# A change to a kernel

A Trainium2 kernel in raw Bass. Each change is traced through the code before it is run; then its result is given, and at the end why.

## The inputs

From the reference program:

~~~python
D_MODEL = 1024
BATCH = 1
SEQ = 256
DEPTH = 2
HEAD_DIM = 64
DIL_PATTERNS = ((128, 1), (512, 4), (2048, 16))
DIL_HEADS_PER_GROUP = 4
DIL_HEADS = len(DIL_PATTERNS) * DIL_HEADS_PER_GROUP
DIL_QBLOCK = 64
NA_HEADS = 8
GRID_W = 64
NA_ROWS_MAX = 8
NA_COLS = 16
NA_QCOLS = 16
D_FF = 2816
ROPE_THETA = 10000.0
RMS_EPS = 1e-6
NEG_INF = -1e30
DIL_QKV = 3 * DIL_HEADS * HEAD_DIM
NA_QKV = 3 * NA_HEADS * HEAD_DIM
IN_WIDTH = DIL_QKV + NA_QKV + 2 * D_MODEL
kernel_name = 'hybrid_dilated_neighbourhood_macaron'
_drawn_inputs = setup_inputs
def setup_inputs(seed: int = 0) -> dict:
    key = jax.random.key(seed)
    ks = jax.random.split(key, 14)
    f32 = jnp.float32
    def normal(k, shape, scale):
        return jax.random.normal(k, shape, f32) * scale
    def gain(k, shape):
        return 1.0 + 0.05 * jax.random.normal(k, shape, f32)
    return {
        'x': normal(ks[0], (BATCH, SEQ, D_MODEL), 1.0),
        'ffn1_norm': gain(ks[1], (DEPTH, D_MODEL)),
        'ffn1_w_up': normal(ks[2], (DEPTH, D_MODEL, 2 * D_FF), D_MODEL ** -0.5),
        'ffn1_w_down': normal(ks[3], (DEPTH, D_FF, D_MODEL), D_FF ** -0.5),
        'mix_norm': gain(ks[4], (DEPTH, D_MODEL)),
        'w_in': normal(ks[5], (DEPTH, D_MODEL, IN_WIDTH), D_MODEL ** -0.5),
        'na_rel_bias': normal(ks[6], (DEPTH, NA_HEADS, 2 * NA_ROWS_MAX - 1, 2 * NA_COLS - 1), 0.1),
        'w_branch_a': normal(ks[7], (DEPTH, DIL_HEADS_PER_GROUP * HEAD_DIM, D_MODEL), (DIL_HEADS_PER_GROUP * HEAD_DIM) ** -0.5),
        'w_branch_b': normal(ks[8], (DEPTH, NA_HEADS * HEAD_DIM, D_MODEL), (NA_HEADS * HEAD_DIM) ** -0.5),
        'w_out': normal(ks[9], (DEPTH, D_MODEL, D_MODEL), D_MODEL ** -0.5),
        'ffn2_norm': gain(ks[10], (DEPTH, D_MODEL)),
        'ffn2_w_up': normal(ks[11], (DEPTH, D_MODEL, 2 * D_FF), D_MODEL ** -0.5),
        'ffn2_w_down': normal(ks[12], (DEPTH, D_FF, D_MODEL), D_FF ** -0.5),
        'final_norm': gain(ks[13], (D_MODEL,)),
    }
def setup_inputs(seed=0):
    import zlib
    import numpy as np
    out = dict(_drawn_inputs(seed))
    spreads = {}
    factors = {'mix_norm': 3.63, 'na_rel_bias': 3.984}
    for name, (base, spread) in spreads.items():
        noise = np.random.default_rng([zlib.crc32(name.encode()), seed]).standard_normal(out[name].shape)
        drawn = base * np.exp(spread * noise) if base else spread * noise
        out[name] = jnp.asarray(drawn.astype(out[name].dtype))
    for name, factor in factors.items():
        out[name] = (out[name] * factor).astype(out[name].dtype)
    return out
~~~

## The kernel

This version passes the check below. Parts that the changes do not touch are left out, as marked.

~~~python
from contextlib import ExitStack
import concourse.bass as bass
import numpy as np
from concourse import mybir
ALU = mybir.AluOpType
ACT = mybir.ActivationFunctionType
F32 = mybir.dt.float32
F32R = mybir.dt.float32r
BF16 = mybir.dt.bfloat16
P = 128
SEQ = 256
TT = SEQ // P
D = 1024
KT = D // P
DEPTH = 2
D_FF = 2816
HD = 64
HALF = HD // 2
DIL_PATTERNS = ((128, 1), (512, 4), (2048, 16))
GROUPS = len(DIL_PATTERNS)
GROUP_HEADS = 4
DIL_HEADS = GROUPS * GROUP_HEADS
NA_HEADS = 8
HEADS = DIL_HEADS + NA_HEADS
GRID_W = 64
NA_COLS = 16
REL_ROWS, REL_COLS = 15, 31
DIL_W = DIL_HEADS * HD
STRIDE = DIL_PATTERNS[1][1]
RUN = SEQ // STRIDE
assert all(d % STRIDE == 0 for _, d in DIL_PATTERNS[1:]) and P % RUN == 0
NA_W = NA_HEADS * HD
NA_AT = 3 * DIL_W
GATE_AT = NA_AT + 3 * NA_W
EPS = 1e-6
NEG_INF = -1e30
NB = 512
GAP = 1920
UNIT = 2048
RING = 3
FC = 256
CHUNKS = D_FF // FC
F_UNITS = 3 * CHUNKS
M_UNITS = 30
L_UNITS = 2 * F_UNITS + M_UNITS
F1_AT, M_AT, F2_AT = 0, F_UNITS, F_UNITS + M_UNITS
assert F_UNITS % RING == 0 and M_UNITS % RING == 0
PHASES = 3
PAIRS = HEADS // 2
DIL_PAIRS = DIL_HEADS // 2
NA_BLOCKS = GRID_W // NA_COLS
NA_KCOLS = 2 * NA_COLS
ROWS_N = SEQ // GRID_W
NA_KEYS = ROWS_N * NA_KCOLS
NA_Q = SEQ // NA_BLOCKS
QUARTER = P // 4
REL_SPAN = 2 * ROWS_N - 1
STRIP = (REL_SPAN - 1) * REL_COLS + NA_KCOLS + NA_COLS
NA_KINDS = 3
KIND = (0, 1, 1, 2)
assert NA_COLS * NA_HEADS == P and NA_KEYS == P and 2 * NA_Q == P and NA_BLOCKS == 2 * TT
V_AT, VC_AT, NQ_AT, G_AT, BA_AT, BB_AT, O_AT = 6, 8, 9, 15, 23, 24, 26
PROJ_CHUNKS = 12
QK_CHUNKS = (0, 1, 2, 5, 6)
Y_AT = 22
C_MASK = 0
C_BLOCK = C_MASK + TT * SEQ
C_NAMASK = C_BLOCK + (GROUPS - 1) * P
C_COS = C_NAMASK + GRID_W
C_SIN = C_COS + TT * HALF
C_IDENT = C_SIN + TT * HALF
C_ALL = C_IDENT + P
def chunk_steps(i):
    if i < 4:
        return (2 * i, 2 * i + 1)
    if i == 4:
        return (VC_AT,)
    return (NQ_AT + 2 * (i - 5), NQ_AT + 2 * (i - 5) + 1)
def step_chunk(m):
    for i in range(PROJ_CHUNKS):
        if m in chunk_steps(i):
            return i, chunk_steps(i).index(m)
    return None, 0
SCORES_AT = {9: (0,), 10: (1,), 11: (2, 3), 13: (4, 5), 16: (6, 7), 18: (8, 9)}
TURN_AT = {10: 0, 11: 1, 12: 2, 14: 4, 17: 6, 19: 8}
TURN_MID = {12: 3, 14: 5, 17: 7, 19: 9}
VALUES_AT = {12: (1,), 13: (2, 3), 16: (4, 5), 18: (6, 7), 20: (8, 9)}
VALUES_MID = {10: (0,)}
MIX_AT = 19
def first_of(p):
    return p if p < 2 else p // 2 * 2
def end_of(p):
    return p + 1 if p < 2 else p // 2 * 2 + 2
def build(nc, x_in, gains, w_up, w_down, w_in, rel_bias, w_a, w_b, w_out, consts, out):
    bias_rows = nc.dram_tensor("bias_rows", [DEPTH, P, NA_HEADS, TT, NA_KEYS], F32, kind="Internal").ap()
    bias_strips = nc.dram_tensor("bias_strips", [DEPTH, P, STRIP], F32, kind="Internal").ap()
    bias_kinds = nc.dram_tensor("bias_kinds", [P, NA_KINDS, DEPTH, REL_SPAN * NA_KCOLS], F32, kind="Internal").ap()
    v_rows = nc.dram_tensor("v_rows", [DEPTH, SEQ, NA_W], F32, kind="Internal").ap()
    with ExitStack() as ctx:
        def sb(name, shape, dt=F32):
            return ctx.enter_context(nc.sbuf_tensor(name, shape, dt))
        def sem(name):
            return ctx.enter_context(nc.semaphore(name))
        sb("gap", [P, GAP // 4])
        raw = [sb(f"raw{i}", [P, UNIT]) for i in range(RING)]
        w_hi = [sb(f"w_hi{i}", [P, UNIT], F32R) for i in range(RING)]
# ... lines 107 to 138 left out
        gainT = sb("gainT", [P, DEPTH * PHASES * KT])
        na_mask = sb("na_mask", [P, NA_KINDS, NA_KCOLS])
        a_hi = a_both[:, :, 0, :]
        a_lo = a_both[:, :, 1, :]
# ... lines 143 to 146 left out
        flat_probs = probs[:, :, :, :].rearrange("p a t k -> p (a t k)")
        def blocks(flat, i):
            return flat[:, i * NB:(i + 1) * NB].rearrange("p (b s) -> p b s", b=2)
        u_low, u_sum, tanh_u, v_low = (blocks(flat_gates, 4 + i) for i in range(4))
# ... lines 151 to 165 left out
        banks = [ctx.enter_context(nc.psum_tensor(f"banks{i}", [P, 2, NB], F32)) for i in range(4)]
        bank = [banks[i // 2][:, i % 2, :] for i in range(8)]
        U_BANKS, V_BANKS = banks[0], banks[1]
        TR = (2, 3, 4, 6)
        ROWS = 7
        ACC = ((4, 5), (6, 7))
        PROJ = ((0, 1), (4, 5))
        SC = (6, 7)
        PT, OB = 2, 3
        YT = (6, 7, 2)
        BANK_A = ((0, 1), (6, 7))
        BANK_B = ((4, 2), (5, 3))
        MT = (0, 1)
# ... lines 179 to 182 left out
        gain_loaded = sem("gain_loaded")
        gain_rows_loaded = sem("gain_rows_loaded")
        gain_turned = sem("gain_turned")
        gainT_ready = sem("gainT_ready")
        bias_spread = [sem(f"bias_spread{l}") for l in range(DEPTH)]
        strips_written = sem("strips_written")
        na_mask_loaded = sem("na_mask_loaded")
        kinds_loaded = sem("kinds_loaded")
        kinds_masked = sem("kinds_masked")
        kinds_written = sem("kinds_written")
        v_written = sem("v_written")
        v_near_loaded = sem("v_near_loaded")
        bias_loaded = sem("bias_loaded")
        raw_arrived = [sem(f"raw_arrived{i}") for i in range(RING)]
        hi_done = sem("hi_done")
        first_arrived = sem("first_arrived")
        part_arrived = [sem(f"part_arrived{h}") for h in range(4)]
        part_hi = sem("part_hi")
        part_lo = sem("part_lo")
        lo_done = sem("lo_done")
        split_free = sem("split_free")
        x_updated = sem("x_updated")
        xg_ready = sem("xg_ready")
        xT_done = sem("xT_done")
        xT_hi = sem("xT_hi")
        xT_lo = sem("xT_lo")
        squares_done = sem("squares_done")
        pool_chain = sem("pool_chain")
        end_mean = sem("end_mean")
        numbers_set = sem("numbers_set")
        rstd_ready = sem("rstd_ready")
        rows_turned = sem("rows_turned")
        rows_ready = sem("rows_ready")
        u_low_done = sem("u_low_done")
        u_read = sem("u_read")
        u_scaled = sem("u_scaled")
        tanh_done = sem("tanh_done")
# ... lines 220 to 262 left out
        GROUP4 = ((0, 0), (1, 0), (0, 1), (1, 1))
        GROUP_END = ((0, 0), (0, 1), (1, 0), (1, 1))
        LAST = DEPTH * PHASES
        def groups(ph):
            return GROUP_END if ph == LAST else GROUP4
        def residues(rows):
            return rows.rearrange("(j r) d -> r j d", r=STRIDE)
        def stream_part(tile, r):
            at = r * RUN % P
            return tile[at:at + RUN, r * RUN // P, :]
        def yT_parts(yT, j):
            src = bank[YT[j]][:, :].rearrange("p (f s) -> p f s", f=2)
            if j == 0:
                return [(yT[:, 0:2, :], src)]
            return [(by_residue(yT[:, 2 * j + f, :]), by_block(src[:, f, :])) for f in range(2)]
        def keys(h):
            return SEQ if h < GROUP_HEADS else P
        def head_part(flat, h, t):
            at = h % 4 * SEQ + t * P
            return flat[:, at:at + P]
        def score_at(h, t):
            return t * SEQ if h < GROUP_HEADS else h // 2 % 2 * SEQ + t * P
        def probs_part(h, t):
            return probs[:, h % 2, t, :] if h < GROUP_HEADS else head_part(flat_probs, h, t)
        def product_at(h, t):
            return ((h // 2 % 2 if h >= GROUP_HEADS else 0) * 2 * TT + h % 2 * TT + t) * HD
        def turned_bank(h):
            if keys(h) == SEQ:
                return bank[PT + h % 2][:, 0:SEQ * TT]
            return bank[PT][:, h % 2 * SEQ:(h % 2 + 1) * SEQ]
        def first_key_col(c):
            return min(max(c * NA_COLS - NA_COLS // 2, 0), GRID_W - NA_KCOLS)
        def by_block(flat):
            return flat.rearrange("p (c g s) -> p g c s", c=NA_BLOCKS, s=NA_COLS // STRIDE)
        def by_residue(flat):
            return flat.rearrange("p (g c s) -> p g c s", c=NA_BLOCKS, s=NA_COLS // STRIDE)
        def unit_used(eng, l, at, u, c=None):
            n = l * L_UNITS + at + u + 1 + RING
            eng.wait_ge(split_free, n if c is None else n + c * 3)
        def load_x(eng, g):
            t, n = GROUP4[g]
            runs = x[:, t, n * NB:(n + 1) * NB]
            for i in range(P // RUN):
                r = t * (P // RUN) + i
                eng.dma_start(runs[i * RUN:(i + 1) * RUN, :], residues(x_in)[r, :, n * NB:(n + 1) * NB]).then_inc(x_loaded[g], 16)
        def x_ready(eng, ph, g):
            if ph == 0:
                eng.wait_ge(x_loaded[g], 16 * P // RUN)
            else:
                eng.wait_ge(x_updated, (ph - 1) * 4 + g + 1)
# ... lines 313 to 315 left out
            def unit(n, slot, parts):
                sp.wait_ge(lo_done, n + 1)
                for dst, src in parts(raw[slot]):
                    sp.dma_start(dst, src).then_inc(raw_arrived[slot], 16)
            def up_unit(f, l, c, a):
                src = w_up[f].rearrange("l (k p) n -> l p k n", p=P)
                def parts(place):
                    to = place[:, :].rearrange("p (k n) -> p k n", n=FC)
                    for h in range(2):
                        cols = src[:, :, 4 * h:4 * h + 4, a * D_FF:(a + 1) * D_FF]
                        yield to[:, 4 * h:4 * h + 4, :], cols[l, :, :, bass.ts(c, FC)]
                return parts
            def rows_unit(w, l, k0):
                src = w.rearrange("l (k p) n -> l p k n", p=P)
                def parts(place):
                    for j in range(2):
                        yield place[:, j * D:(j + 1) * D], src[l, :, k0 + j, :]
                return parts
            def down_unit(f, l, c):
                rows = w_down[f].rearrange("l (k p) n -> l k p n", p=P)
                def parts(place):
                    for j in range(2):
                        yield place[:, j * D:(j + 1) * D], rows[l, c * 2 + j, :, :]
                return parts
            def cols_unit(l, c0, a):
                src = w_in.rearrange("l (k p) n -> l p k n", p=P)
                def parts(place):
                    to = place[:, :].rearrange("p (k n) -> p k n", n=NB)
                    for j in range(2):
                        k = 4 * a + 2 * j
                        yield to[:, 2 * j:2 * j + 2, :], src[l, :, k:k + 2, c0:c0 + NB]
                return parts
            def qk_unit(l, g, a):
                src = w_in.rearrange("l (k p) n -> l p k n", p=P)
                w = GROUP_HEADS * HD
                def parts(place):
                    to = place[:, :].rearrange("p (k n) -> p k n", n=NB)
                    for j in range(2):
                        c0 = j * DIL_W + g * w
                        yield to[:, :, j * w:(j + 1) * w], src[l, :, 4 * a:4 * a + 4, c0:c0 + w]
                return parts
            def last_v_unit(l):
                src = w_in.rearrange("l (k p) n -> l p k n", p=P)
                c0 = 2 * DIL_W + NB
                def parts(place):
                    to = place[:, :].rearrange("p (k n) -> p k n", n=DIL_W - NB)
                    for j in range(2):
                        yield to[:, 4 * j:4 * j + 4, :], src[l, :, 4 * j:4 * j + 4, c0:NA_AT]
                return parts
            def first_part(a, h):
                src = w_up[0].rearrange("l (k p) n -> l p k n", p=P)
                to = raw[a][:, :].rearrange("p (k n) -> p k n", n=FC)
                for k in (4 * h, 4 * h + 2):
                    arrived = first_arrived if (a, k) == (0, 0) else part_arrived[2 * a + h]
                    sp.dma_start(to[:, k:k + 2, :], src[0, :, k:k + 2, a * D_FF:a * D_FF + FC]).then_inc(arrived, 16)
            def feed_forward(f, l, at):
                n0 = l * L_UNITS + at
                if n0 > 0:
                    unit(n0, 0, up_unit(f, l, 0, 0))
                    unit(n0 + 1, 1, up_unit(f, l, 0, 1))
                with sp.Fori(1, CHUNKS) as c:
                    unit(n0 + c * 3 - 1, 2, up_unit(f, l, c, 0))
                    unit(n0 + c * 3, 0, up_unit(f, l, c, 1))
                    unit(n0 + c * 3 + 1, 1, down_unit(f, l, c - 1))
                unit(n0 + F_UNITS - 1, 2, down_unit(f, l, CHUNKS - 1))
# ... lines 381 to 425 left out
        def _(pool):
            for tile, number in ((minus_half, -0.5), (eps4, 4 * EPS)):
                pool.memset(tile, number).then_inc(numbers_set, 1)
            def norm_factors(ph):
                pool.wait_ge(squares_done, ph * 4 + 4)
                pool.tensor_tensor(mean_sq4, half_sums[:, 0, :], half_sums[:, 1, :], ALU.add).then_inc(pool_chain, 1)
                pool.wait_ge(pool_chain, ph * 4 + 1)
                pool.tensor_tensor(mean_sq4, mean_sq4, eps4, ALU.add).then_inc(pool_chain, 1)
                pool.wait_ge(pool_chain, ph * 4 + 2)
                pool.tensor_tensor(half_rstd, mean_sq4, minus_half, ALU.pow).then_inc(pool_chain, 1)
                pool.wait_ge(pool_chain, ph * 4 + 3)
                pool.tensor_tensor(rstd, half_rstd, half_rstd, ALU.add).then_inc(pool_chain, 1)
                pool.wait_ge(pool_chain, ph * 4 + 4)
                pool.tensor_tensor(half_rstd2, rstd, half_rstd, ALU.mult).then_inc(rstd_ready, 1)
            pool.wait_ge(numbers_set, 2)
            norm_factors(0)
# ... lines 442 to 461 left out
            for i in range(NA_KINDS):
                part = kinds[:, i, :, :, :].rearrange("p l d k -> p (l d) k")
                more = na_mask[:, i, :].unsqueeze(1).to_broadcast([P, DEPTH * REL_SPAN, NA_KCOLS])
                pool.tensor_tensor(part, part, more, ALU.add).then_inc(kinds_masked, 1)
            pool.wait_ge(kinds_masked, NA_KINDS)
            pool.dma_start(bias_kinds.rearrange("p i l y -> p (i l y)"),
# ... lines 468 to 482 left out
            for l in range(DEPTH):
# ... lines 484 to 494 left out
                wts = mix_d[:, :, :].rearrange("p g j -> p (g j)").unsqueeze(2).to_broadcast([P, DIL_HEADS * TT, HD])
                pool.tensor_tensor(oh, oh, wts, ALU.mult).then_inc(mix_part, 1)
                pool.wait_ge(mix_part, l * 2 + 1)
                og = [o_dil[:, g * GROUP_HEADS:(g + 1) * GROUP_HEADS, :, :] for g in range(GROUPS)]
# ... lines 499 to 509 left out
        def _(act):
# ... lines 511 to 514 left out
            def hi(l, at, u, c=None):
                slot = (at + u) % RING
                n = l * L_UNITS + at + u
                turn = l * (L_UNITS // RING) + (at + u) // RING + 1
                if c is not None:
                    n = n + c * 3
                    turn = turn + c
                act.wait_ge(raw_arrived[slot], (turn if slot == 2 else turn - 1) * 32)
                act.wait_ge(split_free, n + 1)
                act.activation(w_hi[slot][:, :], raw[slot][:, :], ACT.Copy).then_inc(hi_done, 1)
            def transposed_hi(ph, g):
                t, n = GROUP4[g]
                act.wait_ge(xT_done, ph * 4 + g + 1)
                for j in range(4):
                    k = 4 * n + j
                    upper = act.activation(a_hi[:, k, t * P:(t + 1) * P], bank[TR[g]][:, j * P:(j + 1) * P], ACT.Copy,
                                           scale=gainT[:, ph * KT + k:ph * KT + k + 1])
                upper.then_inc(xT_hi, 1)
            def sum_squares(ph, g):
                t, n = groups(ph)[g]
                x_ready(act, ph, g)
                if g >= 2:
                    act.wait_ge(squares_done, ph * 4 + g - 1)
                act.activation(squares[:, g % 2 * NB:(g % 2 + 1) * NB], x[:, t, n * NB:(n + 1) * NB], ACT.Square,
                               scale=(1 if ph == LAST else 2) * D ** -0.5,
                               accum_out=half_sums[:, n, t:t + 1]).then_inc(squares_done, 1)
# ... lines 541 to 557 left out
            def next_hi(l, f, at):
                if f == 0 or l < DEPTH - 1:
                    hi(l, at, F_UNITS)
            def feed_forward(l, f, at):
# ... lines 562 to 567 left out
                def u_lower(c):
                    if isinstance(c, int) and c == 0:
                        unit_used(act, l, at, 0)
                    else:
                        unit_used(act, l, at, -1, c)
                    act.activation(u_low, U_BANKS[:, :, SEQ:2 * SEQ], ACT.Copy).then_inc(u_low_done, 1)
                def v_lower(c):
                    if isinstance(c, int) and c == 0:
                        unit_used(act, l, at, 1)
                    else:
                        unit_used(act, l, at, 0, c)
                    act.activation(v_low, V_BANKS[:, :, SEQ:2 * SEQ], ACT.Copy).then_inc(v_low_done, 1)
                def tanh(c):
                    act.wait_ge(u_scaled, ff * CHUNKS + c + 1)
                    act.activation(tanh_u, u_sum, ACT.Tanh).then_inc(tanh_done, 1)
                def hT_upper(c, dst):
                    act.wait_ge(hT_done, ff * CHUNKS + c + 1)
                    act.activation(dst, hT, ACT.Copy).then_inc(hT_hi_done, 1)
                u_lower(0)
                hi(l, at, 3)
                v_lower(0)
                act.wait_ge(rows_turned, ff + 1)
                act.activation(half_rstd_rows, bank[ROWS][:, 0:SEQ], ACT.Copy).then_inc(rows_ready, 1)
                hi(l, at, 4)
                tanh(0)
# ... lines 593 to 607 left out
            def mixer(l):
                ph = l * PHASES + 1
                input_begin(l, ph, M_AT)
                for m in range(M_UNITS):
# ... lines 612 to 616 left out
                    if i is not None and chunk_steps(i)[-1] == m - 1:
# ... lines 618 to 621 left out
                        for t in range(TT):
# ... lines 623 to 627 left out
                            if i >= 8:
                                g0 = (i - 8) * NB
                                act.activation(gates[:, t, g0:g0 + NB], src[:, :], ACT.Tanh,
                                               scale=half_rstd[:, t:t + 1]).then_inc(gates_done, 1)
                                continue
                            w = NB
# ... lines 634 to 637 left out
                            else:
                                dst = qk_raw[:, t, :]
                            act.activation(dst, src[:, 0:w], ACT.Copy, scale=rstd[:, t:t + 1]).then_inc(proj_read, 1)
                    for p in SCORES_AT.get(m, ()):
                        for hh in range(2):
# ... lines 643 to 649 left out
                    for j, i in enumerate(QK_CHUNKS):
                        if m == chunk_steps(i)[-1] + 2:
                            act.wait_ge(qkT_done, l * 5 + j + 1)
                            for s in range(2):
# ... lines 654 to 660 left out
                                if i == 5:
# ... lines 662 to 664 left out
                                    turned.then_inc(qkT_read, 1)
                                    continue
                                act.activation(dst, ft, ACT.Copy, scale=HD ** -0.5 if is_q else 1.0).then_inc(qkT_read, 1)
                    if m == MIX_AT:
                        act.wait_ge(mix_exp_in, l + 1)
                        act.activation(mix_e[:, :, :], mix_d[:, :, :], ACT.Exp).then_inc(mix_exp, 1)
                    if m == Y_AT:
                        for j in range(3):
                            act.wait_ge(yT_done, l * 3 + j + 1)
                            for dst, src in yT_parts(yT_hi, j):
                                half = act.activation(dst, src, ACT.Copy)
                            half.then_inc(yT_hi_done, 1)
                    if m == O_AT - 1:
                        for g, (t, n) in enumerate(GROUP4):
                            act.wait_ge(mT_done, l * 4 + g + 1)
                            act.activation(a_hi[:, 4 * n:4 * n + 4, t * P:(t + 1) * P],
                                           bank[MT[g % 2]][:, :].rearrange("p (k s) -> p k s", k=4),
                                           ACT.Copy).then_inc(mT_hi, 1)
            def first_quarter_hi(q):
                act.wait_ge((first_arrived, part_arrived[0])[q], 16)
                part = slice(q * NB, (q + 1) * NB)
                act.activation(w_hi[0][:, part], raw[0][:, part], ACT.Copy).then_inc(part_hi, 1)
            def first_hi(a, h):
                act.wait_ge(part_arrived[2 * a + h], 32)
                half = act.activation(w_hi[a][:, h * D:(h + 1) * D], raw[a][:, h * D:(h + 1) * D], ACT.Copy)
                half.then_inc(part_hi if h == 0 else hi_done, 1)
            act.wait_ge(warm_set, 1)
            act.activation(credits[:, 2 * RING:2 * RING + 1], warm[:, 0:1], ACT.Copy)
            act.wait_ge(gainT_ready, 1)
            transposed_hi(0, 0)
            transposed_hi(0, 1)
            first_quarter_hi(0)
            first_quarter_hi(1)
            first_hi(1, 0)
            sum_squares(0, 0)
            transposed_hi(0, 2)
            sum_squares(0, 1)
            first_hi(0, 1)
            transposed_hi(0, 3)
            first_hi(1, 1)
            sum_squares(0, 2)
            sum_squares(0, 3)
            act.dma_start(cst[:, 0:C_IDENT], consts[:, 0:C_IDENT]).then_inc(consts_loaded, 16)
            for l in range(DEPTH):
                feed_forward(l, 0, F1_AT)
                mixer(l)
                feed_forward(l, 1, F2_AT)
            for t in range(TT):
                for n in range(2):
                    sum_squares(LAST, 2 * t + n)
                act.wait_ge(rstd_ready, LAST + t + 1)
                act.wait_ge(xg_ready, 2 * t + 1)
                act.activation(xg[:, t, 0:NB], xg[:, t, 0:NB], ACT.Copy, scale=rstd[:, t:t + 1]).then_inc(left_ready, 1)
                act.wait_ge(left_ready, t + 1)
                act.wait_ge(result_ready, t + 1)
                r = t * P // RUN + 1
                act.dma_start(residues(out)[r, :, :], stream_part(xg, r)).then_inc(out_written, 16)
            act.wait_ge(out_written, 16 * STRIDE)
        @block.vector
        def _(dve):
# ... lines 725 to 727 left out
            def lo(l, at, u, c=None):
                slot = (at + u) % RING
                n = l * L_UNITS + at + u
                if c is not None:
                    n = n + c * 3
                dve.wait_ge(hi_done, n + 1)
                dve.tensor_tensor(w_lo[slot][:, :], raw[slot][:, :], w_hi[slot][:, :].bitcast(F32),
                                  ALU.subtract).then_inc(lo_done, 1)
            def update(l, ph, end, g):
                t, n = groups(ph)[g]
                if g < 3:
                    dve.wait_ge(acc_done, (ph - 1) * 3 + g + 1)
                else:
                    unit_used(dve, l, end, -1)
                part = x[:, t, n * NB:(n + 1) * NB]
                factor = 0.5 if (ph - 1) % PHASES == 1 else half_rstd[:, t:t + 1]
                dve.scalar_tensor_tensor(part, bank[ACC[t][n]][:, :], factor, part, ALU.mult, ALU.add).then_inc(x_updated, 1)
            def scaled(g):
                t, n = groups(LAST)[g]
                dve.wait_ge(x_updated, (LAST - 1) * 4 + g + 1)
                dve.tensor_tensor(xg[:, t, n * NB:(n + 1) * NB], x[:, t, n * NB:(n + 1) * NB],
                                  gain[:, n * NB:(n + 1) * NB], ALU.mult).then_inc(xg_ready, 1)
            def transposed_lo(ph, g):
                t, n = GROUP4[g]
                dve.wait_ge(xT_hi, ph * 4 + g + 1)
                for j in range(4):
                    k = 4 * n + j
                    lower = dve.scalar_tensor_tensor(a_lo[:, k, t * P:(t + 1) * P], bank[TR[g]][:, j * P:(j + 1) * P],
                                                     gainT[:, ph * KT + k:ph * KT + k + 1],
                                                     a_hi[:, k, t * P:(t + 1) * P].bitcast(F32), ALU.mult, ALU.subtract)
                lower.then_inc(xT_lo, 1)
            def input_groups(l, ph, at):
                update(l, ph, at, 0)
                update(l, ph, at, 1)
                transposed_lo(ph, 0)
                transposed_lo(ph, 1)
                update(l, ph, at, 2)
                update(l, ph, at, 3)
                lo(l, at, 1)
                transposed_lo(ph, 2)
                if at == M_AT:
                    lo(l, at, 2)
                transposed_lo(ph, 3)
            def end_groups(l):
                dve.wait_ge(gain_loaded, 16)
                for t in range(TT):
# ... lines 774 to 782 left out
                    dve.tensor_scalar(xg[:, t, NB:2 * NB], xg[:, t, NB:2 * NB], rstd[:, t:t + 1], None,
                                      ALU.mult).then_inc(result_ready, 1)
            def next_lo(l, f, at):
                if f == 0 or l < DEPTH - 1:
                    lo(l, at, F_UNITS)
            def feed_forward(l, f, at):
# ... lines 789 to 792 left out
                def u_add(c):
                    dve.wait_ge(u_low_done, ff * CHUNKS + c + 1)
                    dve.tensor_tensor(u_sum, U_BANKS[:, :, 0:SEQ], u_low, ALU.add).then_inc(u_read, 1)
                def u_scale(c):
                    dve.wait_ge(u_read, ff * CHUNKS + c + 1)
                    dve.tensor_tensor(u_sum, u_sum, half_rstd_rows.unsqueeze(1).to_broadcast([P, 2, SEQ]),
                                      ALU.mult).then_inc(u_scaled, 1)
                def gate(c):
                    dve.wait_ge(tanh_done, ff * CHUNKS + c + 1)
                    dve.scalar_tensor_tensor(tanh_u, tanh_u, 1.0, u_sum, ALU.add, ALU.mult).then_inc(gated_done, 1)
                def v_add(c):
                    dve.wait_ge(v_low_done, ff * CHUNKS + c + 1)
                    dve.tensor_tensor(v_low, V_BANKS[:, :, 0:SEQ], v_low, ALU.add).then_inc(v_read, 1)
                def product(c):
                    dve.wait_ge(v_read, ff * CHUNKS + c + 1)
                    dve.wait_ge(gated_done, ff * CHUNKS + c + 1)
                    dve.tensor_tensor(hT, tanh_u, v_low, ALU.mult).then_inc(hT_done, 1)
                def hT_lower(c, dst, upper):
                    dve.wait_ge(hT_hi_done, ff * CHUNKS + c + 1)
                    dve.tensor_tensor(dst, hT, upper.bitcast(F32), ALU.subtract).then_inc(hT_lo_done, 1)
                lo(l, at, 2)
                u_add(0)
# ... lines 815 to 840 left out
            def rope(l, i):
# ... lines 842 to 848 left out
                for j, (half, turn) in enumerate(((0, c), (1, s), (1, c), (0, s))):
                    dve.tensor_tensor(rope_tmp[:, j], heads[:, :, :, half, :], turn, ALU.mult).then_inc(rope_part, 1)
                for half, op in ((0, ALU.subtract), (1, ALU.add)):
                    dve.wait_ge(rope_part, l * 12 + 4 * i + 2 * half + 2)
# ... lines 853 to 868 left out
            def masked(l, h):
# ... lines 870 to 892 left out
                dve.wait_ge(scores_read, l * HEADS + h + 1)
                dve.tensor_scalar(neg_top[:, h, :], top[:, h, :], -1.0, None, ALU.mult).then_inc(neg_top_done, 1)
            def products_read(l, p):
                at = product_at(2 * p, 0)
# ... lines 897 to 908 left out
                dve.tensor_tensor(dst, src, rden[:, :, :].unsqueeze(3).to_broadcast([P, 2, TT, HD]),
                                  ALU.mult).then_inc(o_read, 1)
            def mix_weights(l):
                n = [0]
                tops = top[:, 0:DIL_HEADS, :].rearrange("p (g h) t -> p g (h t)", g=GROUPS)
                dens = den[:, 0:DIL_HEADS, :].rearrange("p (g h) t -> p g (h t)", g=GROUPS)
                def chained(ins):
                    ins.then_inc(mix_chain, 1)
                    n[0] += 1
                    dve.wait_ge(mix_chain, l * 6 + n[0])
# ... lines 919 to 921 left out
                dve.tensor_tensor(mix_d[:, :, :], tops, peak.unsqueeze(1).to_broadcast([P, GROUPS, GROUP_HEADS * TT]),
                                  ALU.subtract).then_inc(mix_exp_in, 1)
                dve.wait_ge(mix_exp, l + 1)
                chained(dve.tensor_tensor(mix_d[:, :, :], mix_e[:, :, :], dens, ALU.mult))
# ... lines 926 to 928 left out
                dve.tensor_tensor(mix_d[:, :, :], mix_e[:, :, :],
                                  mix[:, 4, :].unsqueeze(1).to_broadcast([P, GROUPS, GROUP_HEADS * TT]),
                                  ALU.mult).then_inc(mix_ready, 1)
            def merge(l):
                dve.wait_ge(a_read, l * 4 + 4)
                for g, (t, n) in enumerate(GROUP4):
# ... lines 935 to 940 left out
                    dve.scalar_tensor_tensor(from_b, gates[:, t, D + n * NB:D + (n + 1) * NB], 1.0,
                                             bank[BANK_B[t][n]][:, :], ALU.add, ALU.mult).then_inc(b_read, 1)
                    if g >= 2:
                        merged_lo(l, g - 2)
                    dve.wait_ge(b_read, l * 4 + g + 1)
                    part = merged[:, t, n * NB:(n + 1) * NB]
                    dve.tensor_tensor(part, part, from_b, ALU.add).then_inc(merged_done, 1)
            def mixer(l):
                ph = l * PHASES + 1
                input_groups(l, ph, M_AT)
                dve.wait_ge(consts_loaded, 16)
                for m in range(M_UNITS):
# ... lines 953 to 980 left out
                                half = dve.tensor_tensor(dst, src, upper.bitcast(F32), ALU.subtract)
                            half.then_inc(yT_lo_done, 1)
                    if m == BA_AT:
                        dve.wait_ge(gates_done, l * 8 + 8)
                        for g, (t, n) in enumerate(GROUP4):
                            if g < 3:
                                dve.wait_ge(a_done, l * 3 + g + 1)
                            else:
                                unit_used(dve, l, M_AT, BA_AT)
                            dve.scalar_tensor_tensor(merged[:, t, n * NB:(n + 1) * NB], gates[:, t, n * NB:(n + 1) * NB], 1.0,
                                                     bank[BANK_A[t][n]][:, :], ALU.add, ALU.mult).then_inc(a_read, 1)
            def merged_lo(l, g):
                t, n = GROUP4[g]
                dve.wait_ge(mT_hi, l * 4 + g + 1)
                dve.tensor_tensor(a_lo[:, 4 * n:4 * n + 4, t * P:(t + 1) * P],
                                  bank[MT[g % 2]][:, :].rearrange("p (k s) -> p k s", k=4),
                                  a_hi[:, 4 * n:4 * n + 4, t * P:(t + 1) * P].bitcast(F32),
                                  ALU.subtract).then_inc(mT_lo, 1)
            def first_quarter_lo(q):
                dve.wait_ge(part_hi, q + 1)
                part = slice(q * NB, (q + 1) * NB)
                dve.tensor_tensor(w_lo[0][:, part], raw[0][:, part], w_hi[0][:, part].bitcast(F32),
                                  ALU.subtract).then_inc(part_lo, 1)
            def first_lo(a, h):
                part = slice(h * D, (h + 1) * D)
                if h == 0:
                    dve.wait_ge(part_hi, 3)
                else:
                    dve.wait_ge(hi_done, a + 1)
                half = dve.tensor_tensor(w_lo[a][:, part], raw[a][:, part], w_hi[a][:, part].bitcast(F32), ALU.subtract)
                half.then_inc(part_lo if h == 0 else lo_done, 1)
            dve.wait_ge(gain_turned, 1)
            dve.tensor_copy(gainT[:, :], bank[5][:, 0:LAST * KT]).then_inc(gainT_ready, 1)
            dve.wait_ge(gainT_ready, 1)
            transposed_lo(0, 0)
            transposed_lo(0, 1)
            first_quarter_lo(0)
            first_quarter_lo(1)
            first_lo(1, 0)
            transposed_lo(0, 2)
            first_lo(0, 1)
            transposed_lo(0, 3)
            first_lo(1, 1)
            for l in range(DEPTH):
                feed_forward(l, 0, F1_AT)
                mixer(l)
                feed_forward(l, 1, F2_AT)
            end_groups(DEPTH - 1)
        @block.tensor
        def _(pe):
            def product(dst, s_hi, s_lo, m_hi, m_lo, start, stop):
                pe.matmul(dst, s_hi, m_hi, start=start, stop=False)
                pe.matmul(dst, s_hi, m_lo, start=False, stop=False)
                return pe.matmul(dst, s_lo, m_hi, start=False, stop=stop)
            def split_ready(l, at, u, c=None):
                n = l * L_UNITS + at + u
                if c is not None:
                    n = n + c * 3
                pe.wait_ge(lo_done, n + 1 + RING)
            def cols(slot, t, a, dst, start, stop, js=range(4), nk=4):
                w = UNIT // nk
                for j in js:
                    k = nk * a + j
                    mm = product(dst[:, 0:w], a_hi[:, k, t * P:(t + 1) * P], a_lo[:, k, t * P:(t + 1) * P],
                                 w_hi[slot][:, j * w:(j + 1) * w], w_lo[slot][:, j * w:(j + 1) * w],
                                 start and j == 0, stop and j == nk - 1)
                return mm
            def rows(slot, s_hi, s_lo, k0, t, n, dst, start, stop):
                for j in range(2):
                    at = j * D + n * NB
                    mm = product(dst[:, :], s_hi[:, k0 + j, t * P:(t + 1) * P], s_lo[:, k0 + j, t * P:(t + 1) * P],
                                 w_hi[slot][:, at:at + NB], w_lo[slot][:, at:at + NB], start and j == 0, stop and j == 1)
                return mm
            def spin(n):
                for _ in range(n):
                    pe.matmul(bank[7][:, :], warm[:, 0:P], warm[:, :], start=True, stop=True)
            def input_transposes(ph, g):
                t, n = GROUP4[g]
                x_ready(pe, ph, g)
                for j in range(4):
                    c = n * NB + j * P
                    tr = pe.transpose(bank[TR[g]][:, j * P:(j + 1) * P], x[:, t, c:c + P], ident)
                tr.then_inc(xT_done, 1)
            def input_products(l, ph, at, part):
                for a in range(2):
                    split_ready(l, at, a)
                    for t in range(TT):
                        pe.wait_ge(xT_lo, ph * 4 + 2 * a + t + 1)
                        part(a, t, (0, 1))
                        if a == 0:
                            input_transposes(ph, t + 2)
                        part(a, t, (2, 3))
            def up(slot, pair, ks, between=None, blocks=(0, 1)):
                for b in blocks:
                    if b == 1 and between is not None:
                        between()
                    for k in ks:
                        at = k * FC + b * P
                        w = w_hi[slot][:, at:at + P]
                        both = a_both[:, k, :, :].rearrange("p h s -> p (h s)")
                        if k == 0:
                            mm = pe.matmul(pair[:, b, :], w, both, start=True, stop=False)
                        mm = pe.matmul(pair[:, b, 0:SEQ], w_lo[slot][:, at:at + P], a_hi[:, k, :], start=False, stop=False)
                        if k > 0:
                            mm = pe.matmul(pair[:, b, :], w, both, start=False, stop=k == KT - 1)
                return mm
            FIRST, SECOND = range(0, KT // 2), range(KT // 2, KT)
            def turn_rows(l, ph):
                pe.wait_ge(rstd_ready, ph + 1)
                for t in range(TT):
                    tr = pe.transpose(bank[ROWS][:, t * P:(t + 1) * P], half_rstd[:, t:t + 1].to_broadcast([P, P]), ident)
                tr.then_inc(rows_turned, 1)
            def first_products(l, ph, at):
                if ph == 0:
                    for g in range(1, 3):
                        input_transposes(0, g)
                        spin(5)
                    pe.wait_ge(xT_lo, 2)
                    for b in range(2):
                        for q in range(2):
                            pe.wait_ge(part_lo, q + 1)
                            up(0, U_BANKS, (2 * q, 2 * q + 1), blocks=(b,))
                    input_transposes(0, 3)
                    pe.wait_ge(part_lo, 3)
                else:
                    split_ready(l, at, 0)
                    pe.wait_ge(xT_lo, ph * 4 + 2)
                    up(0, U_BANKS, FIRST, lambda: input_transposes(ph, 2))
                    input_transposes(ph, 3)
                    split_ready(l, at, 1)
                up(1, V_BANKS, FIRST)
                split_ready(l, at, 0)
                pe.wait_ge(xT_lo, ph * 4 + 4)
                up(0, U_BANKS, SECOND).then_inc(split_free, 1)
                if ph > 0:
                    turn_rows(l, ph)
                split_ready(l, at, 1)
                up(1, V_BANKS, SECOND).then_inc(split_free, 1)
                if ph == 0:
                    turn_rows(l, ph)
            def feed_forward(l, f, at):
# ... lines 1122 to 1124 left out
                def down(c, slot, s_hi, s_lo, start):
                    pe.wait_ge(hT_lo_done, done + c + 1)
                    for g, (t, n) in enumerate(GROUP4):
                        mm = rows(slot, s_hi, s_lo, 0, t, n, bank[ACC[t][n]], start, False)
                    mm.then_inc(split_free, 1)
                def up_pair(c):
                    split_ready(l, at, -1, c)
                    pe.wait_ge(u_read, done + c)
                    up(2, U_BANKS, range(KT)).then_inc(split_free, 1)
                    split_ready(l, at, 0, c)
                    pe.wait_ge(v_read, done + c)
                    up(0, V_BANKS, range(KT)).then_inc(split_free, 1)
                first_products(l, ph, at)
                def chunk(c, first):
                    up_pair(c)
                    split_ready(l, at, 1, c)
                    down(c - 1, 1, hT_hi, hT_lo, first)
# ... lines 1142 to 1146 left out
                def group(slot, s_hi, s_lo, g, stop):
                    t, n = order[g]
                    return rows(slot, s_hi, s_lo, 0, t, n, bank[ACC[t][n]], False, stop)
# ... lines 1150 to 1162 left out
            def next_transposes(ph, g):
                if ph < LAST:
                    input_transposes(ph, g)
            def qk_transposes(l, j, i):
                if i < GROUPS:
                    pe.wait_ge(rope_done, (l * GROUPS + i + 1) * 2)
                    src = qk_rot
                else:
                    pe.wait_ge(proj_read, l * 16 + 2 * i + 2)
                    src = qk_raw
                for f in range(4):
                    for t in range(TT):
                        at = (f % 2) * SEQ + t * P
                        tr = pe.transpose(bank[PROJ[i % 2][f // 2]][:, at:at + P], src[:, t, f * P:(f + 1) * P], ident)
                tr.then_inc(qkT_done, 1)
# ... lines 1178 to 1200 left out
            def turn_probs(l, h):
                pe.wait_ge(exp_done, l * HEADS + h + 1)
                if h >= 2:
                    pe.wait_ge(probsT_read, l * HEADS + h // 2 * 2)
                if h == 3:
                    pe.wait_ge(o_read, l * PAIRS + 1)
                for k in range(keys(h) // P):
                    for t in range(TT):
                        part = probs_part(h, t)[:, k * P:(k + 1) * P]
                        tr = pe.transpose(turned_bank(h)[:, k * SEQ + t * P:k * SEQ + (t + 1) * P], part, ident)
                tr.then_inc(probsT_done, 1)
# ... lines 1212 to 1245 left out
                def first_chunk(a, t, js):
                    mm = cols((M_AT + a) % RING, t, a, bank[PROJ[0][t]], a == 0, a == 1, js)
                    if js[-1] < 3:
                        return
                    if t == 1:
                        mm.then_inc(split_free, 1)
                    elif a == 1:
                        mm.then_inc(proj_done, 1)
                def merged_transposes(g):
                    t, n = GROUP4[g]
                    pe.wait_ge(merged_done, l * 4 + g + 1)
                    if g >= 2:
                        pe.wait_ge(mT_lo, l * 4 + g - 1)
                    for j in range(4):
                        c = n * NB + j * P
                        tr = pe.transpose(bank[MT[g % 2]][:, j * P:(j + 1) * P], merged[:, t, c:c + P], ident)
                    tr.then_inc(mT_done, 1)
# ... lines 1263 to 1339 left out
                def group(j, g, start, stop):
                    t, n = GROUP4[g]
                    return rows((M_AT + O_AT + j) % RING, a_hi, a_lo, 2 * j, t, n, bank[ACC[t][n]], start, stop)
# ... lines 1343 to 1375 left out
_INS = ["ffn1_w_up", "ffn1_w_down", "ffn2_w_up", "ffn2_w_down", "w_in", "na_rel_bias", "w_branch_a", "w_branch_b", "w_out"]
# ... lines 1377 to 1397 left out
    parts.append(np.eye(P, dtype=np.float32))
    return np.concatenate(parts, axis=1)
def kernel(**inputs):
# ... lines 1401 to 1408 left out
    ap = {name: nc.dram_tensor(f"{name}_dram", a.shape, F32, kind="ExternalInput").ap() for name, a in arrays.items()}
    out = nc.dram_tensor("out_dram", (SEQ, D), F32, kind="ExternalOutput").ap()
# ... lines 1411 to 1415 left out
~~~

## The check

Each version is built for the chip and then run in the instruction-level simulator with its race detector on. The run must end, and the outputs must be finite and agree with the reference within bounds. A version can fail by a data race, a semaphore race, a deadlock, NaN or inf, wrong values, a read of memory that it has not written, or a refusal by the build. The simulator fills memory that was never written with NaN and refuses most reads of bytes that still belong to an earlier tile.

## Change 1, to the kernel above

~~~diff
--- before.py
+++ after.py
@@ -198,6 +198,8 @@
         first_arrived = sem("first_arrived")
         part_arrived = [sem(f"part_arrived{h}") for h in range(4)]
         part_hi = sem("part_hi")
+        quarter_hi = sem("quarter_hi")
+        pair_lo = sem("pair_lo")
         part_lo = sem("part_lo")
         lo_done = sem("lo_done")
         split_free = sem("split_free")
@@ -680,10 +682,9 @@
                             act.activation(a_hi[:, 4 * n:4 * n + 4, t * P:(t + 1) * P],
                                            bank[MT[g % 2]][:, :].rearrange("p (k s) -> p k s", k=4),
                                            ACT.Copy).then_inc(mT_hi, 1)
-            def first_quarter_hi(q):
-                act.wait_ge((first_arrived, part_arrived[0])[q], 16)
-                part = slice(q * NB, (q + 1) * NB)
-                act.activation(w_hi[0][:, part], raw[0][:, part], ACT.Copy).then_inc(part_hi, 1)
+            def second_quarter_hi():
+                act.wait_ge(part_arrived[0], 16)
+                act.activation(w_hi[0][:, NB:2 * NB], raw[0][:, NB:2 * NB], ACT.Copy).then_inc(part_hi, 1)
             def first_hi(a, h):
                 act.wait_ge(part_arrived[2 * a + h], 32)
                 half = act.activation(w_hi[a][:, h * D:(h + 1) * D], raw[a][:, h * D:(h + 1) * D], ACT.Copy)
@@ -693,15 +694,14 @@
             act.wait_ge(gainT_ready, 1)
             transposed_hi(0, 0)
             transposed_hi(0, 1)
-            first_quarter_hi(0)
-            first_quarter_hi(1)
+            second_quarter_hi()
+            sum_squares(0, 0)
             first_hi(1, 0)
-            sum_squares(0, 0)
             transposed_hi(0, 2)
-            sum_squares(0, 1)
             first_hi(0, 1)
             transposed_hi(0, 3)
             first_hi(1, 1)
+            sum_squares(0, 1)
             sum_squares(0, 2)
             sum_squares(0, 3)
             act.dma_start(cst[:, 0:C_IDENT], consts[:, 0:C_IDENT]).then_inc(consts_loaded, 16)
@@ -996,15 +996,27 @@
                                   bank[MT[g % 2]][:, :].rearrange("p (k s) -> p k s", k=4),
                                   a_hi[:, 4 * n:4 * n + 4, t * P:(t + 1) * P].bitcast(F32),
                                   ALU.subtract).then_inc(mT_lo, 1)
+            def first_quarter_hi():
+                dve.wait_ge(first_arrived, 16)
+                dve.tensor_copy(w_hi[0][:, 0:NB], raw[0][:, 0:NB]).then_inc(quarter_hi, 1)
+            def pair_of_two_lo(g, h):
+                t, n = GROUP4[g]
+                dve.wait_ge(xT_hi, g + 1)
+                for j in (2 * h, 2 * h + 1):
+                    k = 4 * n + j
+                    lower = dve.scalar_tensor_tensor(a_lo[:, k, t * P:(t + 1) * P], bank[TR[g]][:, j * P:(j + 1) * P],
+                                                     gainT[:, k:k + 1], a_hi[:, k, t * P:(t + 1) * P].bitcast(F32),
+                                                     ALU.mult, ALU.subtract)
+                lower.then_inc(pair_lo if h == 0 else xT_lo, 1)
             def first_quarter_lo(q):
-                dve.wait_ge(part_hi, q + 1)
+                dve.wait_ge((quarter_hi, part_hi)[q], 1)
                 part = slice(q * NB, (q + 1) * NB)
                 dve.tensor_tensor(w_lo[0][:, part], raw[0][:, part], w_hi[0][:, part].bitcast(F32),
                                   ALU.subtract).then_inc(part_lo, 1)
             def first_lo(a, h):
                 part = slice(h * D, (h + 1) * D)
                 if h == 0:
-                    dve.wait_ge(part_hi, 3)
+                    dve.wait_ge(part_hi, 2)
                 else:
                     dve.wait_ge(hi_done, a + 1)
                 half = dve.tensor_tensor(w_lo[a][:, part], raw[a][:, part], w_hi[a][:, part].bitcast(F32), ALU.subtract)
@@ -1012,10 +1024,13 @@
             dve.wait_ge(gain_turned, 1)
             dve.tensor_copy(gainT[:, :], bank[5][:, 0:LAST * KT]).then_inc(gainT_ready, 1)
             dve.wait_ge(gainT_ready, 1)
-            transposed_lo(0, 0)
-            transposed_lo(0, 1)
+            first_quarter_hi()
             first_quarter_lo(0)
+            pair_of_two_lo(0, 0)
+            pair_of_two_lo(1, 0)
             first_quarter_lo(1)
+            pair_of_two_lo(0, 1)
+            pair_of_two_lo(1, 1)
             first_lo(1, 0)
             transposed_lo(0, 2)
             first_lo(0, 1)
@@ -1092,14 +1107,15 @@
                 tr.then_inc(rows_turned, 1)
             def first_products(l, ph, at):
                 if ph == 0:
-                    for g in range(1, 3):
-                        input_transposes(0, g)
-                        spin(5)
+                    input_transposes(0, 1)
+                    spin(7)
+                    pe.wait_ge(pair_lo, 2)
+                    pe.wait_ge(part_lo, 1)
+                    up(0, U_BANKS, (0, 1))
+                    input_transposes(0, 2)
                     pe.wait_ge(xT_lo, 2)
-                    for b in range(2):
-                        for q in range(2):
-                            pe.wait_ge(part_lo, q + 1)
-                            up(0, U_BANKS, (2 * q, 2 * q + 1), blocks=(b,))
+                    pe.wait_ge(part_lo, 2)
+                    up(0, U_BANKS, (2, 3))
                     input_transposes(0, 3)
                     pe.wait_ge(part_lo, 3)
                 else:
~~~

### Trace

**Step 1. The hunks.**
- H1: adds semaphores `quarter_hi` and `pair_lo`.
- H2: ACT loses `first_quarter_hi(q)` and keeps `second_quarter_hi` (`w_hi[0][:, 512:1024]`, increments `part_hi`).
- H3: ACT prologue reordered; `sum_squares(0, 0)` earlier, `sum_squares(0, 1)` later.
- H4: DVE gains `first_quarter_hi` (writes F32R `w_hi[0][:, 0:512]`) and `pair_of_two_lo` (banks `TR[0]=2`, `TR[1]=3`, `a_lo`). The waits change to `quarter_hi`/`part_hi` 1 and `part_hi` 2.
- H5: DVE prologue reordered.
- H6: PE at `ph == 0` is reordered, with `input_transposes(0, 2)` now between `up(0, U_BANKS, (0, 1))` and `up(0, U_BANKS, (2, 3))`; one `spin(7)` on bank 7.

**Step 2. Semaphore counts.**
- `part_hi`: `second_quarter_hi` gives 1 and `first_hi(1, 0)` gives 2. `first_hi(0, 1)` and `first_hi(1, 1)` increment `hi_done`. DVE waits for 1, then 2, so each value has one producer.
- `quarter_hi`: one increment, one wait for 1.
- `part_lo`: quarter 0 gives 1, quarter 1 gives 2, `first_lo(1, 0)` gives 3. PE waits 1, 2, 3.
- `pair_lo`: two increments, and PE waits for 2.
- `xT_lo`: `pair_of_two_lo(0, 1)` gives 1, `(1, 1)` gives 2, `transposed_lo(0, 2)` gives 3, `(0, 3)` gives 4. The total stays 4, so later waits `ph * 4 + ...` hold.
- `first_arrived`: one DMA, `(a, k) == (0, 0)`, for k = 0, 1 at `FC = 256`, which is columns 0:512. The wait for 16 moves from ACT to DVE. `part_arrived[0]` gets one DMA (k = 2), and its wait for 16 is unchanged.

No wait can be met by two different increments.

**Step 3. The DVE copy into `w_hi[0]`.** `raw[0][:, 0:NB]` is read after `dve.wait_ge(first_arrived, 16)`. The next instruction, `first_quarter_lo(0)`, reads the copied bytes on the same engine. The Trainium skill ("VectorE: DVE Perf Modes") states that a same-engine read after write needs a semaphore; `dve.wait_ge(quarter_hi, 1)` supplies it.

Is the operand legal? Both sides are SBUF, 4-byte, [128, 512], partition 0, with no overlap. On a Vector copy with a float32r output the Trainium skill does not say. What can be traced is the value. `w_lo = raw - w_hi` is formed from the bytes actually stored, so `w_hi + w_lo` equals `raw` whatever rounding the copy applies. If the copy did not round, the matmul would see an unrounded hi with a zero lo for k = 0, 1 of one unit only. The risk of a refusal stays open but small, and no printed line shows one.

The earlier `gainT` copy is fenced by `dve.wait_ge(gainT_ready, 1)`.

**Step 4. `pair_of_two_lo`.** For g = 0, (t, n) = (0, 0), and for g = 1, (1, 0), so k = j. The case h = 0 writes `a_lo[:, 0:2]` and h = 1 writes `a_lo[:, 2:4]`, for both t. Together they cover what `transposed_lo(0, 0)` and `(0, 1)` wrote. `gainT[:, k:k + 1]` equals `ph * KT + k` at ph = 0.

`xT_hi >= g + 1` is incremented by the last of ACT's four copies from `bank[TR[g]]`. DVE therefore reads bank 2 and bank 3 only after ACT has finished there, and ACT itself waited on `xT_done`. Each instruction has one PSUM tensor input. The four calls write disjoint parts of `a_lo` and read none of it.

**Step 5. PE reads in the first `up` calls.**
- `up(0, U_BANKS, (0, 1))` reads `a_both[:, k]` for k = 0, 1 over all 256 columns, plus `w_hi`/`w_lo[0]` at `k * 256 + b * 128`, up to 511. `pair_lo >= 2` covers `a_lo`, and through `xT_hi >= 2` also `a_hi`. `part_lo >= 1` covers `w_lo`, and through `quarter_hi` also `w_hi`.
- `up(..., (2, 3))` reads columns 512:1023, after `xT_lo >= 2` and `part_lo >= 2`.
- `up(1, V_BANKS, FIRST)` follows `part_lo >= 3`, as before.

Accumulation: `start=True` occurs only at k = 0, for b = 0 on bank 0 and b = 1 on bank 1, writing the whole 512 columns. The groups now interleave, but in separate banks. The transposes between them target banks 4 and 6, so they clear no bits of banks 0 and 1.

**Step 6. Bank conflicts.**
- Do the `V_BANKS` writes (banks 2, 3) meet DVE's reads there? The last reads are `pair_of_two_lo(0, 1)` and `(1, 1)`, which raise `xT_lo` to 2. PE has passed `pe.wait_ge(xT_lo, 2)` before those writes. The h = 0 reads are covered by `pair_lo >= 2`.
- Bank 4 is written later than before and read after `xT_done >= 3`. Bank 6 is unchanged.
- Banks 0 and 1 are now first written before `xT_lo >= 2`. No printed line reads them in the prologue; the only gain read is bank 5. The PE prologue is left out.
- The removed block held the waits `xT_lo` 2 and `part_lo` 1, 2, and all reappear. `x_ready` travels with `input_transposes`.
- Bank 7: the spins precede `turn_rows` in matmul order.

**Step 7. Deadlock.** Run the three queues by hand.
1. PE does transposes 0 (left out) and 1, giving `xT_done` 2. ACT runs `transposed_hi` 0 and 1, giving `xT_hi` 2.
2. DVE runs the copy, `first_quarter_lo(0)` and both h = 0 pairs, giving `part_lo` 1 and `pair_lo` 2.
3. PE runs `up (0, 1)` and transpose 2, giving `xT_done` 3.
4. ACT runs `second_quarter_hi`, `sum_squares(0, 0)` and `first_hi(1, 0)`. These wait only on DMAs, so `part_hi` reaches 2 before ACT blocks on `xT_done >= 3`.
5. DVE reaches `part_lo` 2, `xT_lo` 2 and `part_lo` 3 without needing `xT_hi` 3.
6. PE runs `up (2, 3)` and transpose 3, giving `xT_done` 4. ACT finishes; DVE reaches `xT_lo` 4 and both `lo_done` increments.

Every wait is met by an earlier item, provided the `first_part` and `x` loads are issued without waiting on compute; those call sites are left out and are not changed.

**Step 8. `sum_squares` order.** The calls still run g = 0, 1, 2, 3, so `squares_done` counts 1 to 4 in the same order. g = 2 reuses `squares[:, 0:512]` after `squares_done >= 1`, and g = 3 reuses the other half after `>= 2`, which is the increment of g = 1. g = 1 and g = 2, now neighbours, write different halves and different `half_sums` entries, `[0, 1]` and `[1, 0]`. The allocation of `squares` is left out, so aliasing cannot be checked. g = 0 moves by one place and g = 1 stays inside the prologue. Pool still waits for 4.

**Step 9. Ring reuse.** `raw[0]` is refilled after a `lo_done` wait, and `first_lo(0, 1)` raises `lo_done`. DVE's queue is strict FIFO, and its own waits on `quarter_hi` put the new read of `raw[0][:, 0:512]` complete before that. `w_hi[0]` is rewritten by ACT after `split_free`, raised by `up(0, U_BANKS, SECOND)`, downstream of `part_lo >= 1`. Two semaphores are added; the printed and omitted declarations span about 85 lines against the 256 on the core, of which some are reserved.

**Step 10. Forecast.** No race, count mismatch or cycle appears in the printed lines. The riskiest new access is PE reading `a_both[:, 0:2]` and `w_hi[0][:, 0:512]` while DVE still works on k = 2, 3; `pe.wait_ge(pair_lo, 2)` and `pe.wait_ge(part_lo, 1)` close it, and the regions are disjoint. The remaining doubt is the float32r output of the Vector copy, which would show as a build refusal. The version is expected to pass.

Verdict before the run: it passes the check (chance of passing: 85 in 100).

### Result

The version passed the check. It also gave the right result on a Trainium2 chip.

## Why change 1 passed

A near version failed with a data race:

~~~text
PsumBankConflict: PSUM bank conflict (core 0): DVE READ(banks1) and the earlier Activation READ(banks1) both use PSUM bank 2, partitions 0-31, and nothing orders them: the earlier instruction is Activation instruction #9 and engine DVE is only synchronized with Activation instructions through #7.
Prior Instruction I-724 : ACT Activation out=[dt.float32r@a_both_set+1536:[[4096, 128], [1, 128]]] in=[dt.float32@banks1_set+384:[[1024, 128], [1, 128]], 0, dt.float32@gainT_set+3:[[48, 128], [1, 1]], 0] func=ActivationFunctionType.Copy  update:S[xT_hi]++1
[cut]
~~~

From that version to this one:

~~~diff
--- before.py
+++ after.py
@@ -200,5 +200,4 @@
         part_hi = sem("part_hi")
         quarter_hi = sem("quarter_hi")
-        pair_hi = sem("pair_hi")
         pair_lo = sem("pair_lo")
         part_lo = sem("part_lo")
@@ -687,12 +686,4 @@
                 act.wait_ge(part_arrived[0], 16)
                 act.activation(w_hi[0][:, NB:2 * NB], raw[0][:, NB:2 * NB], ACT.Copy).then_inc(part_hi, 1)
-            def pair_of_two_hi(g, h):
-                t, n = GROUP4[g]
-                act.wait_ge(xT_done, g + 1)
-                for j in (2 * h, 2 * h + 1):
-                    k = 4 * n + j
-                    upper = act.activation(a_hi[:, k, t * P:(t + 1) * P], bank[TR[g]][:, j * P:(j + 1) * P], ACT.Copy,
-                                           scale=gainT[:, k:k + 1])
-                upper.then_inc(pair_hi if h == 0 else xT_hi, 1)
             def first_hi(a, h):
                 act.wait_ge(part_arrived[2 * a + h], 32)
@@ -702,7 +693,6 @@
             act.activation(credits[:, 2 * RING:2 * RING + 1], warm[:, 0:1], ACT.Copy)
             act.wait_ge(gainT_ready, 1)
-            for g in range(2):
-                pair_of_two_hi(g, 0)
-                pair_of_two_hi(g, 1)
+            transposed_hi(0, 0)
+            transposed_hi(0, 1)
             second_quarter_hi()
             sum_squares(0, 0)
@@ -1012,5 +1002,5 @@
             def pair_of_two_lo(g, h):
                 t, n = GROUP4[g]
-                dve.wait_ge(pair_hi if h == 0 else xT_hi, g + 1)
+                dve.wait_ge(xT_hi, g + 1)
                 for j in (2 * h, 2 * h + 1):
                     k = 4 * n + j
@@ -1035,7 +1025,7 @@
             dve.tensor_copy(gainT[:, :], bank[5][:, 0:LAST * KT]).then_inc(gainT_ready, 1)
             dve.wait_ge(gainT_ready, 1)
-            pair_of_two_lo(0, 0)
             first_quarter_hi()
             first_quarter_lo(0)
+            pair_of_two_lo(0, 0)
             pair_of_two_lo(1, 0)
             first_quarter_lo(1)
~~~

The most fragile place was the new `pair_of_two_lo`, where DVE reads `bank[TR[g]]` (banks 2 and 3) that ACT also reads. The Trainium skill ("PSUM — Partial Sum Buffer") states that two engines on one bank and quadrant at once collide, reads against reads and disjoint columns included, and that colliding readers mostly get wrong data.

The line that holds it is `dve.wait_ge(xT_hi, g + 1)`. In `transposed_hi`, `upper.then_inc(xT_hi, 1)` sits on the last of four copies, so DVE enters the bank only after ACT has left it.

The near version waited with `pair_hi if h == 0 else xT_hi`, and `pair_hi` rose after ACT's copies j = 0, 1 only. DVE could then read bank 2 while ACT still had j = 2, 3 to read. The message agrees: the prior instruction I-724 reads `banks1_set+384` with `gainT_set+3` and increments `xT_hi`, which is j = 3 of g = 0; it is Activation #9, and DVE was synchronized only through #7, two instructions earlier. The DVE instruction is cut off; it is likely the first read of `pair_of_two_lo(0, 0)`. Message and skill page agree on the rule.

PE's early `up(0, U_BANKS, (0, 1))` is held by `pe.wait_ge(pair_lo, 2)` and `pe.wait_ge(part_lo, 1)`. The version also ran right on a chip.

The trace in hindsight. Step 4 decided it: `xT_hi >= g + 1` comes from the last of ACT's four copies, so DVE reads banks 2 and 3 after ACT. Step 10 ranked PE's early reads as riskiest, while the near version broke at the step 4 line. The result settles the doubt of step 3: the Vector copy into float32r `w_hi[0]` builds and gave right values on the chip. Steps 6 (PE prologue), 7 (call sites of the loads), 8 (`squares` allocation) and 9 (semaphore total, estimated from line spans) rested on left-out lines.

To carry over. When work on a PSUM bank is split into parts so that a second engine can start earlier, check that this engine's wait covers the first engine's last access to that bank and quadrant, not only the columns it needs; two reads collide as well.
